# A change to a kernel

A Trainium2 kernel in raw Bass. Each change is traced through the code before it is run; then its result is given, and at the end why.

## The inputs

From the reference program:

~~~python
D_MODEL = 1024
BATCH = 1
SEQ = 256
DEPTH = 1
CTX_LEN = 256
GRID_W = 64
D_FOURIER = D_MODEL // 2
FOURIER_GROUPS = 4
FOURIER_GROUP_DIM = D_FOURIER // FOURIER_GROUPS
D_REC = D_MODEL - D_FOURIER
REC_HEADS = 4
REC_HEAD_DIM = D_REC // REC_HEADS
CHUNK = 64
SUB_CHUNK = 16
N_EXPERTS = 16
EC_CAPACITY_FACTOR = 2
D_EXPERT = 2816
NORM_EPS = 1e-6
D_IN = D_FOURIER + 5 * D_REC
N_ADA = 6
HEAD_DIM = 64
N_ATTN_HEADS = (D_MODEL // 2) // HEAD_DIM
ATTN_WIDTH = N_ATTN_HEADS * HEAD_DIM
MOBA_BLOCK = 256
MOBA_TOPK = 3
Q_CHUNK = 128
SGU_WIDTH = D_MODEL // 2
N_SGU_GROUPS = 8
SGU_GROUP_DIM = SGU_WIDTH // N_SGU_GROUPS
SGU_CHUNK = 128
D_FF = 4 * D_MODEL
N_MOD = 6
IN_WIDTH = 3 * ATTN_WIDTH + 2 * SGU_WIDTH + 2 * D_MODEL
EPS = 1e-6
_first_inputs = second_inputs
_narrow_inputs = second_inputs
DEPTH_3 = 2
N_ATT_HEADS = 8
ATT_WIDTH = N_ATT_HEADS * HEAD_DIM
N_CONV_GROUPS = 8
CONV_WIDTH = 512
MIX_WIDTH = ATT_WIDTH + CONV_WIDTH
IN_COLS = 4 * ATT_WIDTH + 4 * CONV_WIDTH
def setup_inputs(seed=0):
    out = dict(first_inputs(seed))
    for name, value in second_inputs(seed + 1).items():
        if name != "x":
            out[name + "_2"] = value
    for name, value in third_inputs(seed + 2).items():
        if name != "x":
            out[name + "_3"] = value
    return out
def setup_inputs(seed=0):
    import zlib
    import numpy as np
    out = dict(_drawn_inputs(seed))
    spreads = {}
    factors = {'ctx': 2.885,
     'c_ctx': 3.389,
     'g_mix': 4.074,
     'lb_logits': 3.625,
     'g_rec': 7.449,
     'g_ffn': 3.747,
     'b_ada_3': 8.0,
     'pre_norm_g_3': 7.95,
     'rel_bias_3': 8.0,
     'post_norm_g_3': 8.0}
    for name, (base, spread) in spreads.items():
        noise = np.random.default_rng([zlib.crc32(name.encode()), seed]).standard_normal(out[name].shape)
        drawn = base * np.exp(spread * noise) if base else spread * noise
        out[name] = jnp.asarray(drawn.astype(out[name].dtype))
    for name, factor in factors.items():
        out[name] = (out[name] * factor).astype(out[name].dtype)
    return out
~~~

## The kernel

This version passes the check below. Parts that the changes do not touch are left out, as marked.

~~~python
from contextlib import ExitStack
import numpy as np
import concourse.bass as bass
from concourse import mybir
F32 = mybir.dt.float32
F32R = mybir.dt.float32r
I32 = mybir.dt.int32
ALU = mybir.AluOpType
ACT = mybir.ActivationFunctionType
AX_X = mybir.AxisListType.X
P = 128
T = 256
NT = T // P
D = 1024
KD = D // P
EPS = 1e-6
HEADS = 4
EXPERTS = 16
SLOTS = 2 * T // EXPERTS
F_EXP = 2816
CG = 4
# ... lines 22 to 33 left out
LEVELS = 8
VECTORS = [("c", 8), ("c_ctx", 8), ("c_2", 8), ("c_3", 8), ("b_ada", 48), ("g_mix", 8), ("lb_logits", 16),
           ("g_rec", 4), ("g_ffn", 8), ("g_final", 8), ("b_ada_2", 48), ("g_mix_2", 8), ("g_ffn_2", 8),
           ("g_final_2", 8), ("b_ada_3", 48), ("pre_norm_g_3", 16), ("post_norm_g_3", 16), ("conv_w_3", 24)]
VCOL = {}
_at = 0
for _n, _k in VECTORS:
    VCOL[_n] = _at
# ... lines 42 to 48 stand in the diff
    CCOL[_n] = (_at, _k)
    _at += _k
NCONST = _at
def constants():
    out = np.zeros((P, NCONST), np.float32)
    def put(name, a):
        at, k = CCOL[name]
        out[:, at:at + k] = np.asarray(a).reshape(P, k)
# ... lines 57 to 68 left out
    put("slots", np.broadcast_to(np.arange(1, SLOTS + 1), (P, SLOTS)))
    lv = np.zeros((P, LEVELS, P))
    for n in range(LEVELS - 1):
        m = 1 << n
        a, b = i[:, None], i[None, :]
# ... lines 74 to 79 stand in the diff
                 * np.float32(8)).astype(np.int32)
    bucket = np.where(off > 0, 16, 0) + np.where(n < 8, n, np.minimum(large, 15))
    count = sum(((n <= w // 2) & (n % d == 0)).astype(int) for w, d in ((128, 1), (512, 4), (2048, 16)))
    offsets = np.zeros((33, 512), np.float32)
    offsets[bucket, np.arange(off.size)] = 1.0
# ... lines 85 to 100 left out
EARLY = 5
# ... lines 102 to 122 left out
        self.last = [None] * SLOTS_ALL
        self.before = {}
# ... lines 125 to 138 left out
        both = (at, at + 1) if pair else (at,)
        self.before[u] = sorted({self.last[i] for i in both} - {None})
# ... lines 141 to 157 left out
        self.splits.append(dict(u=u, col=col, w=w, done=done))
        return len(self.splits) - 1
    def dense(self, cols, kinds, turned=(), after=lambda i: None, flips=(), spare=(), order=None, pieces_of=None):
# ... lines 161 to 205 left out
def build(nc, inp, scratch, out):
# ... lines 207 to 212 left out
    ada.append([plan.unit(at=spare)])
    out1 = plan.dense(D, lambda n: ["cat"], after=lambda i: ada[4].append(plan.unit(at=spare)) if i == 0 else None)
# ... lines 215 to 232 left out
        proj2.append(dict(u=u, c0=c0, w=w, items=[
            plan.block(u, n == ns[-1] and s == 1, n=n, col=n * P - c0, src=s) for s in (0, 1) for n in ns]))
# ... lines 235 to 252 left out
        ff2.append(dict(us=us, c0=c0, w=w, at=at, items=[it for it, _ in at[-1]]))
# ... lines 254 to 260 left out
    with ctx:
        sems = {}
        def S(name):
            if name not in sems:
                sems[name] = ctx.enter_context(nc.semaphore(name))
            return sems[name]
# ... lines 267 to 275 left out
        X = sb("X", [P, KD, T])
# ... lines 277 to 280 left out
        mod = sb("mod", [P, 6, 24])
        modc = sb("modc", [P, 24])
        scl = sb("scl", [P, 8, 8])
        rs = sb("rs", [P, HEADS * T])
        small = sb("small", [P, 64])
        WR = sb("WR", [P, KD, EXPERTS])
        cols = sb("cols", [P, 8, KD])
        shx = sb("shx", [P, KD, 2])
        tail = sb("tail", [P, 776 + 1024])
        TMP = tail[:, 0:3 * UCOL].rearrange("p (a b) -> p a b", a=3)
# ... lines 291 to 301 left out
        ps = ctx.enter_context(nc.psum_tensor("ps", [P, 8, 512], F32))
# ... lines 303 to 312 left out
        def C(name):
            at, k = CCOL[name]
            return const[:, at:at + k]
        ident, ones = C("ident"), C("ones")
        def V(name, n=0, k=1):
            return vec[:, VCOL[name] + n:VCOL[name] + n + k]
        K1 = 1024
        SQ = ar(0, KD, T)
        XN = ar(2 * K1, KD, T)
        H = ar(4 * K1, KD, T)
        CTX = ar(6 * K1, KD, T)
        HC = ar(8 * K1, KD, T)
# ... lines 325 to 352 left out
        SEL = ar(7 * K1, NT, EXPERTS, SLOTS)
        XCUR = over("dft_feat", 0, KD, SLOTS)
        PGCUR = over("dft_feat", 256, T)
        HIDT = over("dft_feat", 512, FC, SLOTS)
        WORK = over("levels", 0, T)
        MASK = over("levels", 256, T)
        POS = over("levels", 512, T)
        PGRAW = over("levels", 768, NT, CG * SLOTS)
# ... lines 361 to 366 stand in the diff
        POST = rs[:, 544:576].rearrange("p (t e) -> p t e", t=NT)
        ONE = rs[:, 576:832]
        RELB = ar(22 * K1 + 512, ATT, P // ATT)
# ... lines 370 to 409 left out
        X_HI = x_parts[:, 0:2 * K1].rearrange("p (k t) -> p k t", k=KD)
        X_LO = x_parts[:, 2 * K1:4 * K1].rearrange("p (k t) -> p k t", k=KD)
        C_HI = ctx_parts[:, 0:2 * K1].rearrange("p (k t) -> p k t", k=KD)
# ... lines 413 to 436 left out
        def _(sp):
            def used(u):
                name, n = plan.used[u]
                sp.wait_ge(S(name), n)
            def load(u, dst, src):
                for b in plan.before[u]:
                    used(b)
                sp.dma_start(dst, src).then_inc(w_ready[plan.where[u]], 16)
# ... lines 445 to 456 left out
            sp.dma_start(X[:], inp["xT"]).then_inc(S("x_in"), 16)
            sp.dma_start(vec[:], inp["vec"]).then_inc(S("vec_in"), 16)
            sp.dma_start(const[:, 0:2 * P], inp["const"][:, 0:2 * P]).then_inc(S("small_in"), 16)
            sp.dma_start(CTX, inp["ctxT"]).then_inc(S("x_in"), 16)
            sp.dma_start(REL[0:33, :], inp["rel"]).then_inc(S("rel_in"), 16)
            sp.dma_start(OFFS[0:33, :], inp["offsets"]).then_inc(S("rel_in"), 16)
# ... lines 463 to 465 left out
            def thirds_until(item):
                while third_at[0] < len(THIRD_AT) and (third_at[0] < len(THIRD1) or
# ... lines 468 to 471 left out
                    if n >= len(THIRD1):
                        sp.wait_ge(S("first_used"), n - len(THIRD1) + 1)
                    sp.dma_start(THIRD1[n % len(THIRD1)], inp["w_ada"][0][k * P:(k + 1) * P, c0:c0 + 1024]).then_inc(
                        S(f"first_in{n % len(THIRD1)}"), 16)
                    third_at[0] += 1
            def after_in1(i):
                if i >= RING - 1:
                    thirds_until(used_item[i - RING + 1])
                if i == 2:
                    sp.dma_start(const[:, 2 * P:], inp["const"][:, 2 * P:]).then_inc(S("const_in"), 16)
                    sp.dma_start(WF, inp["w_fourier"][0].rearrange("g c d -> c g d")).then_inc(S("late_in"), 16)
                    sp.dma_start(WR[:], inp["w_router"][0].rearrange("(k p) e -> p k e", p=P)).then_inc(S("late_in"), 16)
# ... lines 484 to 492 left out
            wide = [inp[n].rearrange("a e (p k) f -> (a e) p (k f)", p=P) for n in ("w_exp_gate", "w_exp_up")]
# ... lines 494 to 503 left out
            def load_half(i, h):
                _, first, _, at = EXPERT[i]
                before = [b for j, *b in halves if j == i]
                if before and before[0][h] is not None:
                    used(before[0][h])
                sp.dma_start(SPACE[at][:, UNIT * h:UNIT * h + F_EXP], rows_of(0, i, first + h, 1)).then_inc(
                    S(f"half{i}"), 16)
            sp.wait_ge(S("kt"), 4)
            load_half(0, 1)
            load_ada(4, range(1))
            sp.wait_ge(S("level"), LEVELS + 1)
            load_half(1, 1)
            sp.wait_ge(S("qk_ready"), LEVELS)
            sp.wait_ge(S("bias_stored"), 16 * ATT)
            load_half(2, 1)
            sp.wait_ge(S("s0"), 2)
            load_half(1, 0)
            sp.wait_ge(S("o_done"), HEADS)
            load_half(0, 0)
            load_ada(4, range(1, 2))
            sp.wait_ge(S("x_split"), 3 * KD)
# ... lines 525 to 527 left out
            load_ada(4, range(3, 4))
            used(out1[-1]["u"])
            load_ada(4, range(4, EARLY))
# ... lines 531 to 537 stand in the diff
                for i in range(EXP_UNITS):
                    if e > 0 or i >= FIRST_CYCLE:
                        load_expert(e, i)
            first = in2[0]
            for b in plan.before[first["u"]]:
# ... lines 543 to 552 left out
            for g in proj2:
                dst = slot(g["u"], 2, 4, g["w"])
# ... lines 555 to 560 left out
            def load_thirds(which):
                for n in which:
                    k, c = divmod(n, THIRDS)
                    if n >= len(THIRD):
                        sp.wait_ge(S("third_used"), n - len(THIRD) + 1)
                    sp.dma_start(THIRD[n % len(THIRD)], w_third[k * P:(k + 1) * P, 1024 * c:1024 * c + 1024]).then_inc(
# ... lines 567 to 574 left out
            for c in range(0, KD, 2):
                sp.wait_ge(S("x_final"), c + 2)
                sp.dma_start(out[:, c:c + 2, :], X[:, c:c + 2, :]).then_inc(S("stored"), 16)
            sp.wait_ge(S("stored"), 16 * KD // 2)
        @block.tensor
        def _(pe):
            def unit_ready(u):
                pe.wait_ge(w_ready[plan.where[u]], plan.ready[u])
            def count(ins, name):
                ins.then_inc(S(name), 1)
            def ada_unit(p, kc):
                u = ada[p][kc]
                unit_ready(u)
                first, last = (0, KD - 1) if p != 4 else (0, EARLY - 1) if kc < EARLY else (EARLY, KD - 1)
                if kc == first and p > 0:
                    pe.wait_ge(S("rows_out"), p if kc < EARLY else LATE)
                for i in range(2):
                    for j in range(CG):
                        at = ADA_J * j + ADA_J // 2 * i
                        m = pe.matmul(ps[32 * j:32 * j + 32, 6 + i, 0:ADA_J // 2], conds[:, kc, :],
                                      slot(u, ADA_PASS)[:, at:at + ADA_J // 2], start=(kc == first),
                                      stop=(kc == last), skip_group_check=True)
                count(m, "unit_used")
# ... lines 598 to 665 left out
            def dense_blocks(units, src, first, after=lambda i: None, ready="x_split", each=lambda k, i: None,
                             order=range(KD)):
                for gi, g in enumerate(units):
# ... lines 669 to 677 left out
                    for it in g["items"]:
# ... lines 679 to 685 left out
                        bank = it["bank"]
# ... lines 687 to 716 left out
            sums = [0, 0]
            def column_sums(two):
                sums[0] += KD - 1
                pe.wait_ge(S("sum1"), sums[0])
                m = pe.matmul(ps[:, 5, 0:T], ones, SQ[:, 0, :], start=True, stop=True)
                if two:
                    sums[1] += KD
                    pe.wait_ge(S("sum2"), sums[1])
                    m = pe.matmul(ps[:, 5, T:2 * T], ones, SUM2, start=True, stop=True)
                norms[0] += 1
                count(m, "summed")
# ... lines 728 to 732 left out
            norms = [0]
# ... lines 734 to 768 left out
            pe.wait_ge(S("evacuated"), in1[-1]["items"][-1]["b"] + 1)
            todo = [(2, k) for k in range(KD)] + [(3, k) for k in range(KD)]
            def fill(k):
                for _ in range(k):
                    if todo:
                        p, kc = todo.pop(0)
# ... lines 775 to 792 left out
            pe.wait_ge(S("late_in"), 32)
# ... lines 794 to 805 left out
            for n in range(LEVELS):
# ... lines 807 to 820 left out
                else:
                    for h in range(HEADS):
                        for d in range(2):
                            m = pe.matmul(ps[:, base + d, P * h:P * h + P], KG[:, 4 * d + h, P * d:P * d + P],
                                          QG[:, 4 * d + h, P * (1 - d):P * (1 - d) + P], start=True, stop=True,
                                          skip_group_check=True)
# ... lines 827 to 836 left out
                if n >= 6:
# ... lines 838 to 841 left out
                    for g in range(4):
                        for t in range(NT):
                            m = pe.matmul(ps[:, 5, P * g:P * g + P], KT[:, t, 4 * i + g, :], VC[:, t, P * g:P * g + P],
# ... lines 845 to 850 stand in the diff
                for t in range(NT):
                    pe.matmul(ps[:, h, 0:T], VT[:, t, P * h:P * h + P], AT[:, t, h, :], start=(t == 0), stop=False)
                for d in range(2):
                    m = pe.matmul(ps[:, h, 0:T], S0[:, 4 * d + h, :], QG[:, 4 * d + h, :], start=False, stop=(d == 1))
                count(m, "o_done")
# ... lines 856 to 860 left out
            count(m, "o_summed")
            ada_unit(4, 0)
            pe.wait_ge(S("o_diagonal"), 1)
            for t in range(NT):
# ... lines 865 to 894 stand in the diff
                                  start=(t == 0), stop=(t == NT - 1))
            count(m, "x_first")
            def turn_gates(e):
# ... lines 898 to 910 left out
            def beside_first(i):
                if i == 0:
                    turn(4)
                if i == GATED:
                    pe.wait_ge(S("mod_ready"), 5)
            def expert(e, each=lambda i: None, more=True, later=1):
                pe.wait_ge(S("xcur"), e + 1)
                pe.wait_ge(S("hid_done"), e + 1)
                def landed(i):
# ... lines 920 to 922 left out
                    pe.wait_ge(w_ready[EXPERT[i][3]], e * (16 * 2) + plan.ready[exp0 + EXP_UNITS * later + i] - later * 16 * 2)
                for i, (what, first, n, at) in enumerate(EXPERT):
# ... lines 925 to 930 left out
                    for r in range(n):
# ... lines 932 to 938 left out
                        bank = 0 if what == "gate" else 2
                        for h in range(2):
                            for j in range(CG):
                                a = pitch * r + FJ * j + FJ // 2 * h
                                m = pe.matmul(ps[32 * j:32 * j + 32, bank + h, 0:FJ // 2], XCUR[:, k, :],
                                              SPACE[at][:, a:a + FJ // 2], start=(k == 0), stop=(k == KD - 1),
                                              skip_group_check=True)
# ... lines 946 to 951 left out
                if more:
                    pe.wait_ge(S("xcur"), e + 2)
# ... lines 954 to 965 left out
            rest = raised_dense(in2, True)
            heads_done = [0]
            def attention(rest, units, QA, KA):
                for _ in range(QKV):
                    next(rest)
                def scores(c):
                    n = heads_done[0] + 2 * c
                    if c == 0:
                        pe.wait_ge(S("evacuated"), out_by(units, 7))
# ... lines 975 to 991 left out
                def values(c):
# ... lines 993 to 998 left out
                    for kt in range(NT):
                        for i in range(2):
                            m = pe.matmul(ps[64 * i:64 * i + 64, 7, 0:T], VA[:, kt, P * c + 64 * i:P * c + 64 * i + 64],
                                          PT[:, i, T * kt:T * kt + T], start=(kt == 0), stop=(kt == 1),
                                          skip_group_check=True)
# ... lines 1004 to 1050 left out
            for i, g in enumerate(ff2):
                for b, u in enumerate(g["us"]):
                    lo = slot(u, KD, g["w"], of=ring_lo)
                    pe.wait_ge(S("ff_split"), KD * (b + 1))
                    for it, (_, s) in zip(g["items"], g["at"][b]):
                        pe.wait_ge(S("w_split"), s + 1)
                        if b == 0:
                            pe.wait_ge(S("evacuated"), it["b"] - 3)
# ... lines 1059 to 1074 left out
        def _(act):
            made = {}
            def link(ins, name):
                made[name] = made.get(name, 0) + 1
                ins.then_inc(S(name), 1)
                act.wait_ge(S(name), made[name])
            def mark(ins, name):
                made[name] = made.get(name, 0) + 1
                ins.then_inc(S(name), 1)
# ... lines 1084 to 1105 left out
            def evacuate(it, dst, func=ACT.Copy, scale=1.0):
# ... lines 1107 to 1109 left out
                src = ps[:, it["b"] % 4, 0:T]
                if it.get("turned"):
                    src = ps[:, it["b"] % 4, :].rearrange("p (t n) -> p t n", t=NT)
                mark(act.activation(dst, src, func, scale=scale), "evacuated")
            raised = [0]
            def evacuate_scaled(it, dst, func=ACT.Identity, scale=1.0):
# ... lines 1116 to 1119 left out
                mark(act.activation(dst, TMP[:, it["b"] % 3, 0:T], func, scale=scale,
                                    bias=TMP[:, it["b"] % 3, at:at + 1]), "evacuated")
# ... lines 1122 to 1125 left out
            def roots(two, units=None):
                if units is not None:
                    high_parts(units[0]["items"][0]["s"] + HI + 1, group[0])
                root_no[0] += 1
                act.wait_ge(S("mean_square"), root_no[0])
                mark(act.activation(rs[:, 0:T], rs[:, 0:T], ACT.Sqrt), "rooted")
                if units is not None:
# ... lines 1133 to 1162 stand in the diff
                           vec[:, 0:32].rearrange("p (c k) -> p c k", c=4), ACT.Silu).then_inc(S("conds_ready"), 1)
            act.wait_ge(S("lb_sub"), 1)
            mark(act.activation(small[:, 16:32], small[:, 0:16], ACT.Exp), "lb_exp")
            root()
            root()
# ... lines 1168 to 1173 left out
            def bias_row(h):
                r = P // ATT
                act.dma_start(scratch[h:h + 1, 0:P * 512].rearrange("a (r c j) -> (a r) c j", r=r, j=512)[:, :, 0:511],
                              BROW[r * h:r * h + r, 0:511].unsqueeze(1).broadcast_to([r, ATT, 511])).then_inc(S("bias_stored"), 16)
            def high_modulated(which, c):
                src, dst = ((H, X_HI), (HC, C_HI))[which]
                act.wait_ge(S("h_chunk"), KD * which + c + 1)
                mark(act.activation(dst[:, c, :], src[:, c, :], ACT.Copy), "x_high")
# ... lines 1182 to 1188 stand in the diff
                    n, lat = it["n"], it["src"] == "lat"
                    if n < 4:
                        evacuate(it, U[:, n, :])
# ... lines 1192 to 1230 left out
            act.preload_act_table(ACT.Sqrt)
            act.wait_ge(S("o_mean"), 1)
            mark(act.activation(rs[:, 0:NT * HEADS], rs[:, 0:NT * HEADS], ACT.Sqrt), "o_rooted")
            for g in out1:
                for it in g["items"]:
# ... lines 1236 to 1255 stand in the diff
                act.wait_ge(S("hid_done"), e + 1)
                act.activation(SIL, ps[:, 0:2, 0:FJ // 2], ACT.Silu).then_inc(S("sil"), 1)
            def gates_out(e):
# ... lines 1259 to 1268 stand in the diff
                act.activation(YE, ps[:, 4, 0:T], ACT.Copy).then_inc(S("ye"), 1)
# ... lines 1270 to 1276 stand in the diff
            group[0] = "out2"
            act.wait_ge(S("unit_used"), pe0 + EXPERTS * EXP_UNITS - 3)
            high_parts(starts["in2"] + 1)
            result(EXPERTS - 1)
# ... lines 1281 to 1312 left out
            def gating_norm(h):
                if h == 3:
                    act.wait_ge(S("evacuated"), flipped_by(in2, "vs"))
# ... lines 1316 to 1322 left out
            def softmax_exp(rest, units, between=lambda h: None):
                def exp(n):
                    act.wait_ge(S("row_max"), n + 1)
                    for t in range(NT):
                        mark(act.activation(SC[:, n % 2, T * t:T * t + T], SC[:, n % 2, T * t:T * t + T], ACT.Exp,
                                            bias=small[:, 48 + 2 * (n % 2) + t:49 + 2 * (n % 2) + t],
# ... lines 1329 to 1388 left out
            for l in range(LAYERS3):
# ... lines 1390 to 1422 left out
                for g in out3[l]:
                    if g is out3[l][-1]:
                        act.preload_act_table(ACT.Sqrt)
                    for it in g["items"]:
# ... lines 1427 to 1430 left out
                        mark(act.activation(MIX3[:, n, :], ps[:, it["b"] % 4, 0:T], ACT.Copy,
                                            scale=col(MIX_COL + l, n)), "evacuated")
                roots(False)
        @block.vector
        def _(dve):
            made = {}
            def link(ins, name="dve_step"):
                made[name] = made.get(name, 0) + 1
                ins.then_inc(S(name), 1)
                dve.wait_ge(S(name), made[name])
            def waits(name, n):
                dve.wait_ge(S(name), n)
            tt, ts, stt = dve.tensor_tensor, dve.tensor_scalar, dve.scalar_tensor_tensor
            norms = [0]
            split_next = [0]
            group = ["out1"]
            def low_parts(end, group_end=None):
                while split_next[0] < min(end, starts[group_end or group[0]]):
                    s = split_next[0]
                    c = plan.splits[s]
                    at = slice(c["col"], c["col"] + P)
                    waits("w_high", s + 1)
                    tt(slot(c["u"], KD, c["w"], of=ring_lo)[:, :, at], slot(c["u"], KD, c["w"])[:, :, at],
# ... lines 1454 to 1460 stand in the diff
            def normalise(src, dst=XN, then=lambda c: None, chunks=True):
                norms[0] += 1
                k = norms[0]
                if before:
                    waits(*before.pop())
                waits("summed", k)
                r = rs[:, 0:T]
                link(ts(r, ps[:, 5, 0:T], 1.0 / D, EPS, ALU.mult, ALU.add), "mean_square")
                waits("rooted", k)
                link(dve.reciprocal(r, r))
                for c in range(KD + 2 if chunks else 0):
                    if c < KD:
                        link(tt(dst[:, c, :], src[:, c, :], r, ALU.mult), "normed")
                    if c >= 2:
                        then(c - 2)
# ... lines 1476 to 1479 left out
            def low_modulated(c, x=H, hi=X_HI, lo=X_LO):
                split_no[0] += 1
                waits("x_high", split_no[0])
# ... lines 1483 to 1487 left out
            def scale_columns(gain, plus_one=None, times=None):
                scales[0] += 1
                a = scl[:, scales[0] % 8, :]
                if times is not None:
                    link(tt(a, gain, times, ALU.mult), "scale_ready")
                elif plus_one is None:
# ... lines 1494 to 1504 stand in the diff
            def mod_in(p):
                waits("turned", p + 1)
                bias = [V("b_ada", 0, 24), V("b_ada", 24, 24), V("b_ada_2", 0, 24), V("b_ada_2", 24, 24),
                        V("b_ada_3", 0, 24), mod[:, 4, :], V("b_ada_3", 24, 24)][p]
                k = 24
                if p == 0:
                    k = 16
                    bias = bias[:, 0:k]
                v = ps[:, 4, 0:4 * k].rearrange("p (q j c) -> p j q c", q=k // CG, j=CG)
                bias = bias.rearrange("p (j q) -> p j q", j=CG)
# ... lines 1515 to 1520 left out
            def mark(ins, name):
                made[name] = made.get(name, 0) + 1
                ins.then_inc(S(name), 1)
            def add_to(a, third, k, c, name, n, buffers, before):
# ... lines 1525 to 1527 left out
                else:
                    waits(name + "_used", before[0])
# ... lines 1530 to 1538 left out
            def add_square(c, gain2=None):
# ... lines 1540 to 1544 left out
                if c > 0:
                    if c > 1:
                        waits("sum1", made["sum1"])
# ... lines 1548 to 1566 left out
            def row_roots(two, units=None):
# ... lines 1568 to 1570 left out
                waits("summed", norms[0])
# ... lines 1572 to 1578 left out
                waits("rooted", norms[0])
# ... lines 1580 to 1630 left out
            def modulate_chunk(which, c):
                src, dst = ((XN, H), (CTX, HC))[which]
                shift, scale = shift_scale[which]
# ... lines 1634 to 1658 left out
            waits("evacuated", in1[-1]["items"][-1]["b"] + 1)
# ... lines 1660 to 1712 left out
            for h in range(HEADS):
                waits("o_done", h + 1)
                link(dve.tensor_copy(O[:, h, :], ps[:, h, 0:T]))
                link(tt(SQ[:, h, :], O[:, h, :], O[:, h, :], ALU.mult), "o_squared")
# ... lines 1717 to 1722 stand in the diff
            link(tt(ROOTS, ident.unsqueeze(1).broadcast_to(full), root.unsqueeze(2).broadcast_to(full), ALU.mult),
                 "o_diagonal")
            waits("o_spread", 1)
            o = O.rearrange("p h (t x) -> p t h x", t=NT)
            link(tt(o, o, ps[:, 4:6, :].rearrange("p t (h x) -> p t h x", h=HEADS), ALU.mult))
# ... lines 1728 to 1741 stand in the diff
                link(ts(AFF[:, t, :], AFF[:, t, :], small[:, 38 + t:39 + t], None, ALU.mult),
                     "dve_step" if t == 0 else "aff")
            waits("aff_turned", 1)
            work, mask, pos, one = WORK[0:16, :], MASK[0:16, :], POS[0:16, :], ONE[0:16, :]
            link(dve.tensor_copy(work, ps[0:16, 5, 0:T]))
            for _ in range(SLOTS // 8):
                link(dve.max(small[0:16, 0:8], work))
                link(dve.match_replace(work, small[0:16, 0:8], work, -1.0))
            link(ts(mask, work, 0.0, None, ALU.is_lt))
            link(dve.tensor_tensor_scan(pos, one, mask, 0.0, ALU.mult, ALU.add))
            link(tt(pos, pos, mask, ALU.mult), "pos")
# ... lines 1753 to 1761 stand in the diff
            moe = MOE.rearrange("p (j i) t -> p j (i t)", j=CG)
            with dve.Fori(0, EXPERTS - 1) as e:
                waits("sil", e + 1)
                waits("unit_used", e * EXP_UNITS + (pe0 + LIFTED))
# ... lines 1766 to 1771 stand in the diff
            group[0] = "out2"
            for c in range(KD):
                link(stt(X[:, c, :], MOE[:, c, :], mod[:, 1, 16 + c:17 + c], X[:, c, :], ALU.mult, ALU.add))
            link(dve.memset(rs[:, T:UCOL], 1.0))
            raised_scale(S_IN2, V("g_mix_2", 0, 8), mod[:, 2, 8:16], V("g_final", 0, 8), GF2_IN2)
            raised_scale(S_FF1, V("g_ffn_2", 0, 8), mod[:, 3, 8:16])
            waits("sil", EXPERTS)
            waits("unit_used", pe0 + EXPERTS * EXP_UNITS - EXP_UNITS + LIFTED)
            link(tt(HID.rearrange("p (i f) -> p i f", i=2), SIL, ps[:, 2:4, 0:FJ // 2], ALU.mult), "hid_last")
            dve.transpose(HIDT, HID.rearrange("p (q c) -> p c q", c=FC)).then_inc(S("hid_t"), 1)
            waits("unit_used", pe0 + EXPERTS * EXP_UNITS - 3)
            raised_shift(mod[:, 2, 0:8])
            low_parts(starts["in2"] + 2)
            waits("scattered", EXPERTS + 1)
# ... lines 1786 to 1795 left out
            for c in range(1, KD):
                if c > 1:
                    waits("sum1", made["sum1"])
# ... lines 1799 to 1871 left out
            softmax(in2, lambda h: C("causal"), lambda c: dve.tensor_copy(AO[:, c, :], ps[:, 7, 0:T]),
                    gating_values, "g_final")
# ... lines 1874 to 1941 left out
            for l in range(LAYERS3):
# ... lines 1943 to 1957 left out
                def convolve(h):
                    if h == 5:
                        waits("zp_zero", 1)
                        waits("evacuated", out_by(in3[l], 27))
# ... lines 1962 to 1994 left out
                waits("evacuated", out3[l][-1]["items"][-1]["b"] + 1)
# ... lines 1996 to 2009 left out
        def _(pool):
            made = {}
            def link(ins, name="pool_step"):
                made[name] = made.get(name, 0) + 1
                ins.then_inc(S(name), 1)
                pool.wait_ge(S(name), made[name])
            pool.wait_ge(S("lb_ready"), 1)
            pool.wait_ge(S("first_used"), len(THIRD_AT))
            pool.wait_ge(S("evacuated"), in1[-1]["items"][-1]["b"] + 1)
# ... lines 2019 to 2024 left out
            for n in range(LEVELS):
# ... lines 2026 to 2028 left out
                for d in range(2):
                    v = KGC[:, 4 * d:4 * d + 4, :].rearrange("p g (b two m) -> p (g b) two m", two=2, m=m)[:, :, d, :]
                    tot = pair[:, 2 * nb * d:2 * nb * d + 2 * nb, 1 - d]
                    link(pool.tensor_tensor(v, v, tot.unsqueeze(2).broadcast_to([P, 2 * nb, m]), ALU.mult),
                         "kgc_ready" if n == LEVELS - 1 and d == 1 else "pool_step")
                if n < LEVELS - 1:
# ... lines 2035 to 2040 stand in the diff
            def gates_of(e):
                pool.tensor_copy(AFFCUR, AFF[:, :, e]).then_inc(S("aff_cur"), 1)
                pool.wait_ge(S("aff_cur"), e + 1)
                pool.tensor_tensor(PGRAW.rearrange("p t (j s) -> p t j s", j=CG),
                                   SELCUR.unsqueeze(2).broadcast_to(full),
# ... lines 2046 to 2050 left out
            pool.tensor_copy(SELCUR, later[:, :, 0, :]).then_inc(S("sel_cur"), 1)
            with pool.Fori(1, EXPERTS - 1) as e:
                pool.wait_ge(S("gates"), e)
                pool.wait_ge(S("gathered"), e)
                gates_of(e)
                pool.tensor_copy(SELCUR, later[:, :, e, :]).then_inc(S("sel_cur"), 1)
            pool.wait_ge(S("gates"), EXPERTS - 1)
            pool.wait_ge(S("sel_cur"), EXPERTS - 1)
            gates_of(EXPERTS - 1)
            pool.wait_ge(S("evacuated"), out_by(in3[0], 0))
            link(pool.memset(ZP, 0.0), "zp_zero")
def kernel(**inputs):
# ... lines 2063 to 2084 left out
    inp = {n: nc.dram_tensor("in_" + n, v.shape, mybir.dt.from_np(v.dtype), kind="ExternalInput").ap()
# ... lines 2086 to 2091 left out
~~~

## The check

Each version is built for the chip and then run in the instruction-level simulator with its race detector on. The run must end, and the outputs must be finite and agree with the reference within bounds. A version can fail by a data race, a semaphore race, a deadlock, NaN or inf, wrong values, a read of memory that it has not written, or a refusal by the build. The simulator fills memory that was never written with NaN and refuses most reads of bytes that still belong to an earlier tile.

## Change 1, to the kernel above

~~~diff
--- before.py
+++ after.py
@@ -42,7 +42,8 @@
     _at += _k
 NVEC = _at
 CONSTS = [("ident", 128), ("ones", 128), ("dft_feat", 256), ("dft_cos", 512), ("dft_sin", 512),
-          ("causal", 512), ("tri", 128), ("slots", 32), ("levels", LEVELS * 128)]
+          ("causal", 512), ("tri", 128), ("slots", 32), ("levels", LEVELS * 128),
+          ("comb", 128), ("digit", 8), ("octet", 8)]
 CCOL = {}
 _at = 0
 for _n, _k in CONSTS:
@@ -74,6 +75,9 @@
         lv[:, n] = (a // (2 * m) == b // (2 * m)) & (a // m != b // m)
     lv[:, LEVELS - 1] = np.eye(P)
     put("levels", lv)
+    put("comb", i[:, None] // KD == i[None, :] % (P // KD))
+    put("digit", i[:, None] % KD == np.arange(KD)[None, :])
+    put("octet", i[:, None] // (P // KD) == np.arange(KD)[None, :])
     off = np.arange(-(T - 1), T)
     n = np.abs(off)
     large = 8 + (np.log(np.maximum(n, 1).astype(np.float32) / np.float32(8)) / np.float32(np.log(128.0))
@@ -361,6 +365,13 @@
         SIL = tail[:, 0:FJ].rearrange("p (a b) -> p a b", a=2)
         HID = tail[:, FJ:2 * FJ]
         YE = tail[:, 2 * FJ:2 * FJ + 256]
+        ROW_RT, ROW_R = small[:, 46:46 + NT], small[:, 48:48 + NT]
+        W_SHIFT = tail[:, 0:P].rearrange("p (k e) -> p k e", k=KD)
+        SPREAD = tail[:, P:2 * P].rearrange("p (k c) -> p k c", k=KD)
+        PICKED = tail[:, 2 * P:3 * P].rearrange("p (c k) -> p c k", k=KD)
+        WIDE = tail[:, 1664:1680].rearrange("p (k c) -> p k c", k=KD)
+        LOGIT_BIAS = tail[:, 1680:1696]
+        NARROW = tail[:, 1696:1712]
         SELCUR = rs[:, 832:832 + NT * SLOTS].rearrange("p (t s) -> p t s", t=NT)
         AFFCUR = rs[:, 896:896 + NT]
         AFF = rs[:, 512:544].rearrange("p (t e) -> p t e", t=NT)
@@ -531,7 +542,6 @@
             load_expert(0, 5)
             load_half(3, 1)
             load_half(4, 1)
-            sp.wait_ge(S("h_turned"), 1)
             load_expert(0, 6)
             load_half(4, 0)
             for e in range(EXPERTS):
@@ -845,6 +855,12 @@
                                           start=(t == 0), stop=(t == 1))
                     count(m, "s0")
                 fill(2 if n < LEVELS - 1 else 0)
+            pe.wait_ge(S("router_in"), 1)
+            pe.matmul(ps[:, 4, 2 * P:3 * P], C("comb"), SPREAD.rearrange("p k c -> p (k c)"), start=True, stop=True,
+                      skip_group_check=True)
+            m = pe.matmul(ps[:, 4, 3 * P:3 * P + EXPERTS], ones, W_SHIFT[:, 0, :], start=True, stop=True,
+                          skip_group_check=True)
+            count(m, "router_laid")
             pe.wait_ge(S("level_out"), LEVELS + 1)
             pe.wait_ge(S("s0_out"), 2)
             for h in range(HEADS):
@@ -865,30 +881,40 @@
                 m = pe.matmul(ps[:, 4 + t, :], ones, ROOTS[:, HEADS * t:HEADS * t + HEADS, :], start=True, stop=True)
             count(m, "o_spread")
             dense(out1, after=lambda i: ada_unit(4, 1) if i == 0 else None)
-            column_sums(False)
-            for kc in range(2, EARLY - 1):
-                ada_unit(4, kc)
-            for k in range(KD):
-                pe.wait_ge(S("modulated"), k + 1)
-                for t in range(NT):
-                    m = pe.matmul(ps[:, 4 + t, 0:16], H[:, k, P * t:P * t + P], WR[:, k, :],
-                                  start=(k == 0), stop=(k == KD - 1))
-            count(m, "logits")
+            last = {it["n"]: it["b"] for g in out1 for it in g["items"]}
+            def logits(which):
+                for k in which:
+                    pe.wait_ge(S("evacuated"), last[k] + 1)
+                    for t in range(NT):
+                        m = pe.matmul(ps[:, 4 + t, 0:EXPERTS], X[:, k, P * t:P * t + P], WR[:, k, :],
+                                      start=(k == 0), stop=(k == KD - 1))
+                return m
+            def turn_x(t):
+                for k in range(KD):
+                    m = pe.transpose(ps[:, 2 * t + k // 4, P * (k % 4):P * (k % 4) + P], X[:, k, P * t:P * t + P], ident)
+                count(m, "x_turned")
+            logits(range(KD // 2))
+            sums[0] += KD - 1
+            pe.wait_ge(S("sum1"), sums[0])
             for t in range(NT):
-                for k in range(KD):
-                    m = pe.transpose(ps[:, 2 * t + k // 4, P * (k % 4):P * (k % 4) + P], H[:, k, P * t:P * t + P], ident)
-            count(m, "h_turned")
+                m = pe.matmul(ps[:, 3, t:t + 1], SQ[:, 0, P * t:P * t + P], ones[:, 0:1], start=True, stop=True)
+            norms[0] += 1
+            count(m, "summed")
+            count(logits(range(KD // 2, KD)), "logits")
+            turn_x(0)
             pe.wait_ge(S("aff"), 1)
             for t in range(NT):
                 m = pe.transpose(ps[0:16, 5, P * t:P * t + P], AFF[:, t, :], ident)
             count(m, "aff_turned")
-            ada_unit(4, EARLY - 1)
+            for kc in range(2, EARLY):
+                ada_unit(4, kc)
+            turn_x(1)
             pe.wait_ge(S("pos"), 1)
             for t in range(NT):
                 m = pe.transpose(ps[:, 5, 16 * t:16 * t + 16], POS[0:16, P * t:P * t + P], ident[0:16, 0:16])
             count(m, "pos_turned")
-            pe.wait_ge(S("sel"), 1)
-            pe.wait_ge(S("h_tok"), 4)
+            pe.wait_ge(S("sel_first"), 2)
+            pe.wait_ge(S("x_tok"), 4)
             for c in range(KD):
                 for t in range(NT):
                     m = pe.matmul(ps[:, 3, SLOTS * c:SLOTS * c + SLOTS], HTOK[:, t, P * c:P * c + P], SEL[:, t, 0, :],
@@ -1133,30 +1159,12 @@
                     high_parts(units[0]["items"][0]["s"] + HI + 2, group[0])
                 if two:
                     mark(act.activation(R_FIRST, R_FIRST, ACT.Sqrt), "rooted_first")
-            norm_no = [0]
             root_no = [0]
             def root():
                 root_no[0] += 1
                 act.preload_act_table(ACT.Sqrt)
                 act.wait_ge(S("mean_square"), root_no[0])
                 mark(act.activation(rs[:, 0:T], rs[:, 0:T], ACT.Sqrt), "rooted")
-            def modulate(dst, shift, src=XN, rooted=False, high=None):
-                norm_no[0] += 1
-                k = norm_no[0]
-                if not rooted:
-                    root()
-                act.wait_ge(S("scale_ready"), k)
-                a = k % 8
-                for c in range(KD):
-                    act.wait_ge(S("normed"), KD * (k - 1) + c + 1)
-                    if shift is None:
-                        mark(act.activation(dst[:, c, :], src[:, c, :], ACT.Copy, scale=scl[:, a, c:c + 1]), "scaled")
-                    else:
-                        mark(act.activation(dst[:, c, :], src[:, c, :], ACT.Identity, scale=scl[:, a, c:c + 1],
-                                            bias=shift[:, c:c + 1]), "modulated")
-                        if high is not None:
-                            mark(act.activation(high[:, c, :], src[:, c, :], ACT.Identity, scale=scl[:, a, c:c + 1],
-                                                bias=shift[:, c:c + 1]), "x_high")
             act.wait_ge(S("vec_in"), 16)
             act.wait_ge(S("conds_zero"), 1)
             act.activation(conds[:, :, 0:4].rearrange("p k c -> p c k"),
@@ -1182,7 +1190,6 @@
             high_parts(starts["in1"] + 3)
             for c in range(KD):
                 high_modulated(0, c)
-            norm_no[0] += 2
             done = 0
             for g in in1:
                 for it in g["items"]:
@@ -1236,20 +1243,20 @@
                     high_parts(it["s"] + HI, group[0])
                     act.wait_ge(S("evacuated"), it["b"] + 1)
                     mark(act.activation(SQ[:, it["n"], :], X[:, it["n"], :], ACT.Square), "x_squared")
-            modulate(H, mod[:, 1, 0:8])
+            root_no[0] += 1
+            act.wait_ge(S("mean_square"), root_no[0])
+            mark(act.activation(ROW_RT, ROW_RT, ACT.Sqrt), "rooted")
             act.preload_act_table(ACT.Exp)
             act.wait_ge(S("logit_max"), 1)
             for t in range(NT):
                 mark(act.activation(AFF[:, t, :], AFF[:, t, :], ACT.Exp, bias=small[:, 40 + t:41 + t],
                                     accum_out=small[:, 42 + t:43 + t]), "aff_exp")
-            act.wait_ge(S("h_turned"), 1)
             for t in range(NT):
+                act.wait_ge(S("x_turned"), t + 1)
                 for i in range(2):
                     n = P // 2
                     mark(act.activation(HTOK[:, t, :].rearrange("p (k x) -> p k x", k=KD)[:, :, n * i:n * i + n],
-                                        ps[:, 2 * t + i, :].rearrange("p (x k) -> p k x", k=KD), ACT.Copy), "h_tok")
-            act.wait_ge(S("x_first"), 1)
-            mark(act.activation(XCUR, ps[:, 3, 0:KD * SLOTS].rearrange("p (k s) -> p k s", k=KD), ACT.Copy), "xcur")
+                                        ps[:, 2 * t + i, :].rearrange("p (x k) -> p k x", k=KD), ACT.Copy), "x_tok")
             rows_out(4)
             def gate(e):
                 act.wait_ge(S("unit_used"), e * EXP_UNITS + (pe0 + GATED))
@@ -1259,10 +1266,6 @@
                 act.wait_ge(S("gates"), e + 1)
                 act.wait_ge(S("scattered"), e + 1)
                 act.activation(PGCUR, ps[:, 6, 0:T], ACT.Copy).then_inc(S("pgcur"), 1)
-            def gathered_out(e):
-                act.wait_ge(S("gathered"), e + 1)
-                act.activation(XCUR, ps[:, 5, 0:KD * SLOTS].rearrange("p (k s) -> p k s", k=KD),
-                               ACT.Copy).then_inc(S("xcur"), 1)
             def result(e):
                 act.wait_ge(S("unit_used"), e * EXP_UNITS + (pe0 + EXP_UNITS))
                 act.wait_ge(S("scattered"), e + 1)
@@ -1270,7 +1273,6 @@
             with act.Fori(0, EXPERTS - 1) as e:
                 gate(e)
                 gates_out(e)
-                gathered_out(e)
                 result(e)
             gate(EXPERTS - 1)
             gates_out(EXPERTS - 1)
@@ -1454,7 +1456,7 @@
                        w_hi[:, s % HI, :, :].bitcast(F32), ALU.subtract).then_inc(S("w_split"), 1)
                     split_next[0] += 1
             before = []
-            modulations = {"modulated": 0, "scaled": 0}
+            modulations = {"scaled": 0}
             squares = [0]
             def square(c, src):
                 link(tt(SQ[:, c, :], src[:, c, :], src[:, c, :], ALU.mult), "squared")
@@ -1494,11 +1496,6 @@
                     link(dve.tensor_copy(a, gain), "scale_ready")
                 else:
                     link(stt(a, plus_one, 1.0, gain, ALU.add, ALU.mult), "scale_ready")
-            def rms(src, gain, plus_one=None, times=None, by="modulated", then=lambda c: None):
-                scale_columns(gain, plus_one, times)
-                modulations[by] += KD
-                normalise(src, then=then)
-                before.append((by, modulations[by]))
             def final_square(c):
                 waits("scaled", modulations["scaled"] - KD + c + 1)
                 square(c, X)
@@ -1717,6 +1714,12 @@
             waits("o_summed", 1)
             root = rs[:, 0:NT * HEADS]
             link(ts(root, ps[:, 5, 0:NT * HEADS], 1.0 / P, EPS, ALU.mult, ALU.add), "o_mean")
+            waits("router_laid", 1)
+            picked = [P, 2 * KD, KD]
+            link(tt(PICKED, ps[:, 4, 2 * P:3 * P].rearrange("p (c k) -> p c k", k=KD),
+                    C("octet").unsqueeze(1).broadcast_to(picked), ALU.mult))
+            link(dve.tensor_reduce(WIDE.rearrange("p k c -> p (k c)"), PICKED, AX_X, ALU.add))
+            link(dve.tensor_copy(LOGIT_BIAS, ps[:, 4, 3 * P:3 * P + EXPERTS]))
             waits("o_rooted", 1)
             link(dve.reciprocal(root, root))
             full = [P, NT * HEADS, P]
@@ -1728,14 +1731,24 @@
             for h in range(HEADS):
                 link(stt(CAT[:, HEADS + h, :], O[:, h, :], V("g_rec", h), SG[:, h, :], ALU.mult, ALU.mult))
                 split(CAT, HEADS + h)
+            tokens = [P, KD, SLOTS]
+            def gathered(bank):
+                return ps[:, bank, 0:KD * SLOTS].rearrange("p (k s) -> p k s", k=KD)
+            def scale_picked(bank):
+                link(tt(XCUR, gathered(bank), WIDE[:, :, 0:1].broadcast_to(tokens), ALU.mult), "x_scaled")
+                link(tt(XCUR, XCUR, WIDE[:, :, 1:2].broadcast_to(tokens), ALU.add), "xcur")
             residual(out1, mod[:, 0, 16:24])
-            rms(X, V("g_ffn", 0, 8), mod[:, 1, 8:16])
+            link(dve.memset(ONE[0:16, :], 1.0))
+            norms[0] += 1
+            waits("summed", norms[0])
+            link(ts(ROW_RT, ps[:, 3, 0:NT], 1.0 / D, EPS, ALU.mult, ALU.add), "mean_square")
+            waits("rooted", norms[0])
+            link(dve.reciprocal(ROW_R, ROW_RT))
             waits("logits", 1)
-            waits("modulated", KD)
-            link(dve.tensor_copy(AFF, ps[:, 4:6, 0:16]), "logits_read")
+            for t in range(NT):
+                link(stt(AFF[:, t, :], ps[:, 4 + t, 0:EXPERTS], ROW_R[:, t:t + 1], LOGIT_BIAS, ALU.mult, ALU.add))
             link(dve.tensor_reduce(small[:, 38:40], AFF, AX_X, ALU.max))
             link(ts(small[:, 40:42], small[:, 38:40], -1.0, None, ALU.mult), "logit_max")
-            link(dve.memset(ONE[0:16, :], 1.0))
             waits("aff_exp", 2)
             link(dve.reciprocal(small[:, 38:40], small[:, 42:44]))
             for t in range(NT):
@@ -1753,9 +1766,19 @@
             waits("pos_turned", 1)
             link(dve.tensor_copy(POST, ps[:, 5, 0:32].rearrange("p (t e) -> p t e", t=NT)))
             for t in range(NT):
-                link(tt(SEL[:, t, :, :], POST[:, t, :].unsqueeze(2).broadcast_to([P, EXPERTS, SLOTS]),
-                        C("slots").unsqueeze(1).broadcast_to([P, EXPERTS, SLOTS]), ALU.is_equal),
-                     "dve_step" if t == 0 else "sel")
+                mark(ts(SEL[:, t, 0, :], C("slots"), POST[:, t, 0:1], ROW_R[:, t:t + 1], ALU.is_equal, ALU.mult),
+                     "sel_first")
+            for t in range(NT):
+                link(ts(AFF[:, t, :], AFF[:, t, :], ROW_RT[:, t:t + 1], None, ALU.mult))
+            rest = [P, EXPERTS - 1, SLOTS]
+            for t in range(NT):
+                later = SEL[:, t, 1:, :]
+                link(tt(later, POST[:, t, 1:].unsqueeze(2).broadcast_to(rest),
+                        C("slots").unsqueeze(1).broadcast_to(rest), ALU.is_equal))
+                if t == 0:
+                    waits("x_first", 1)
+                    scale_picked(3)
+                link(ts(later, later, ROW_R[:, t:t + 1], None, ALU.mult), "dve_step" if t == 0 else "sel")
             dve.sem_inc(S("hid_done"), 1)
             link(dve.memset(MOE, 0.0), "acc_done")
             mod_in(4)
@@ -1766,6 +1789,10 @@
                 tt(HID.rearrange("p (i f) -> p i f", i=2), SIL, ps[:, 2:4, 0:FJ // 2], ALU.mult).then_inc(S("hid_done"), 1)
                 waits("hid_done", e + 2)
                 dve.transpose(HIDT, HID.rearrange("p (q c) -> p c q", c=FC)).then_inc(S("hid_t"), 1)
+                waits("gathered", e + 1)
+                tt(XCUR, gathered(5), WIDE[:, :, 0:1].broadcast_to(tokens), ALU.mult).then_inc(S("x_scaled"), 1)
+                waits("x_scaled", e + 2)
+                tt(XCUR, XCUR, WIDE[:, :, 1:2].broadcast_to(tokens), ALU.add).then_inc(S("xcur"), 1)
                 waits("scattered", e + 2)
                 tt(moe, moe, ps[:, 4:8, :], ALU.add).then_inc(S("acc_done"), 1)
                 waits("acc_done", e + 2)
@@ -2035,6 +2062,19 @@
                     o = nxt[n % 2][:, 0:4 * nb]
                     link(pool.tensor_tensor(o, pair[:, :, 0], pair[:, :, 1], ALU.mult))
                     cur = o
+            pool.wait_ge(S("late_in"), 32)
+            pool.wait_ge(S("mod_ready"), 2)
+            scale, shift = NARROW[:, 0:KD], NARROW[:, KD:2 * KD]
+            link(pool.tensor_copy(shift, mod[:, 1, 0:KD]))
+            link(pool.tensor_scalar(scale, mod[:, 1, KD:2 * KD], 1.0, None, ALU.add))
+            link(pool.tensor_tensor(scale, scale, V("g_ffn", 0, KD), ALU.mult))
+            wide = [P, KD, EXPERTS]
+            link(pool.tensor_tensor(W_SHIFT, WR, shift.unsqueeze(2).broadcast_to(wide), ALU.mult))
+            link(pool.tensor_tensor(WR, WR, scale.unsqueeze(2).broadcast_to(wide), ALU.mult))
+            for k in (4, 2, 1):
+                link(pool.tensor_tensor(W_SHIFT[:, 0:k, :], W_SHIFT[:, 0:k, :], W_SHIFT[:, k:2 * k, :], ALU.add))
+            link(pool.tensor_tensor(SPREAD, NARROW.unsqueeze(1).broadcast_to([P, KD, 2 * KD]),
+                                    C("digit").unsqueeze(2).broadcast_to([P, KD, 2 * KD]), ALU.mult), "router_in")
             pool.wait_ge(S("sel"), 1)
             later = SEL[:, :, 1:, :]
             full = [P, NT, CG, SLOTS]
~~~

### Trace

1. Hunks in order.
 - Constants `comb` (128), `digit` (8) and `octet` (8) go after `levels`, with their `put` calls.
 - New views: `ROW_RT` and `ROW_R` in `small` 46:50; `W_SHIFT`, `SPREAD`, `PICKED` in `tail` 0:384; `WIDE`, `LOGIT_BIAS`, `NARROW` in `tail` 1664:1712.
 - SP loses its wait on `h_turned` before `load_expert(0, 6)`.
 - PE adds two matmuls into bank 4 (`router_laid`). Logits now come from `X`, row sums go to bank 3, and `X` is turned in two halves.
 - ACT loses `modulate`, the first `xcur` copy and `gathered_out`.
 - DVE gets `WIDE`, `LOGIT_BIAS`, row roots, a scaled `SEL` and both `XCUR` writes, and loses `rms`.
 - Pool scales `WR` and builds `SPREAD` (`router_in`).

2. Constants and `over` views. The new names come last, so `over("levels", 768, ...)` still ends at 1024 columns. `const[:, 2 * P:]` loads them. Growth is 144 × 4 = 576 bytes per partition; no total can be formed.

3. `tail` spans. FJ = 2816/4 = 704. SIL is 0:704, HID 704:1408, YE 1408:1664, WIDE 1664:1680, LOGIT_BIAS 1680:1696, NARROW 1696:1712, and the tensor ends at 1800. WIDE survives the printed expert buffers. SIL is first written after `hid_done`, after PICKED is consumed. `ROOTS` holds 8 × 128 = 1024 columns and is written after WIDE. Its placement is left out, so an overlap cannot be shown or excluded.

4. Is the feature permutation right? HTOK takes "(x k)" to "k x", so after gathering, partition p in chunk c holds feature 8p+c. In NARROW that feature sits at partition 8(p%16)+c, column p//16.
 - SPREAD[q, d, c'] = NARROW[q, c'] where q%8 = d. `comb` is 1 where q//8 = p%16. The product at p is NARROW[8(p%16)+d, c'] at flat index 16d+c'.
 - Reading it as (c k) with k=8 gives outer index 2d+j and inner index the octet. `octet` picks p//16, and the reduce leaves flat 2d+j, which is WIDE[:, d, j]. With scale in NARROW 0:8, j=0 is scale and j=1 is shift. For p=17, d=3: feature 139 = 128+11, partition 8·1+3 = 11, column 1. It matches.

5. Router algebra. Pool copies shift from `mod[:, 1, 0:KD]` and makes (1+scale)·g_ffn, the slices the old code used. W_SHIFT is formed from the unscaled WR before WR is scaled in place. The folds at k = 4, 2, 1 leave the sum in W_SHIFT[:, 0, :], and `ones` sums over partitions. AFF = X·WR'·ROW_R + bias equals the old logits up to rounding. Pool operands are all SBUF, each step is linked, and WR's load is covered by `late_in` 32.

6. Does Pool see `digit` landed? Pool waits on `late_in`, not visibly on `const_in`; by the Trainium skill's DMA page, sharing a queue does not order completions. Lines inside Pool's level loop are left out, so an indirect wait can be neither confirmed nor denied.

7. Bank 4 at the router matmuls. PE waits only `router_in`; columns 256:400 are written. DVE reads them after `router_laid`, before `o_diagonal`, and PE waits for `o_diagonal` before writing banks 4 and 5 again. An earlier DVE reader of bank 4 is `mod_in`. The place of `mod_in(3)` and the level `base` are left out, so this remains a risk. Each router group is a single matmul, so the second `start=True` clears only bits, not data, by the Trainium skill's PSUM page.

8. Logits and the row sum. `logits(range(4))` waits `evacuated` last[k]+1 and opens banks 4 and 5. The sum matmul writes bank 3, so the open groups keep their bits. `sum1` follows all eight squares, which follow all eight residual reads of banks 0-3. `SQ[:, 0, P*t:...]` as stationary against one column of ones gives a [128,1] sum per token, as ROW_RT needs. `turn_x(0)` takes banks 0 and 1. `turn_x(1)` takes 2 and 3 after `aff`, which follows DVE's read of bank 3. `aff_turned` writes bank 5 after `aff`, after the logits are read. DVE raises `mean_square` once, ACT raises `rooted` once, and both counters step by one.

9. Does removing `h_turned` free a buffer too early? SQ is still read by the sum matmul, and unit 6's place is not printed. SP first runs `load_ada(4, range(4, EARLY))`. The pass-4 units printed are `plan.unit(at=spare)`, and `load` waits for `plan.before[u]`, the slot's last holder. The load of kc=4 is not shown to wait for kc=3; `load_half(3, 1)` and `load_half(4, 1)`, which stand before `load_expert(0, 6)` and wait by `used` for their slots' last holders, likely wait for kc=2 and kc=3 to be used. PE now runs kc=3 inside `for kc in range(2, EARLY)`, after `aff_turned`, after SQ was read. H and XN have no new writer in this phase. The moved loop replaces the removed wait, given that these two halves wait for kc=2 and kc=3.

10. Could that move deadlock? SP stalls at `load_half(3, 1)` until PE uses kc=2. PE reaches kc=2 after `aff`, which needs only DVE, ACT and PE work already fed by out1 units and WR. No cycle appears.

11. First tokens. `sel_first` reaches 2 by two `mark`s; `ts` takes two fp32 pointer scalars, which share a dtype as the Trainium skill requires. `x_tok` reaches 4, so banks 0-3 are read before `x_first` writes bank 3. DVE reads bank 3 in `scale_picked(3)`, and PE waits `xcur` 1 before expert 0 writes it.

12. Gates. AFF is multiplied by ROW_RT after `aff_turned`, and SEL carries ROW_R, so gate times selection is unchanged. Expert 0's SEL, scaled in `sel_first`, is covered too. Pool waits `sel`, last in DVE's sequence, and each earlier write was linked or followed by linked work; the unwaited `sel_first` marks precede several linked instructions on DVE's FIFO.

13. The Fori loop. `x_scaled` is 1 before it. At e=0 it becomes 2 and is awaited as 2; at e=7 it is 9 against 9; at e=14 it is 16 against 16. `xcur` goes 1, then 2 at e=0 and 16 at e=14; PE asks e+2. Bank 5 is read by the first `tt`, which the second waits for, so `xcur` protects it before the scatter writes. DVE waits `gathered` after sending `hid_t`, so the down matmuls are fed. ACT formerly waited `gathered` before `result`, so the gather does not need this expert's scatter. No cycle shows.

14. Dropped counters. `modulated`, `norm_no`, `logits_read`, `h_tok` and `h_turned` have no remaining printed waiter. `scales` advances once less, and the printed raised scales use fixed names.

15. Weighing. No printed line gives a certain fault. The riskiest new access is the expert load that no longer waits for the turn; `load_half`'s wait by `used` with `for kc in range(2, EARLY)` closes it. What remains are bank 4 before `level_out`, the ordering of `digit`, and the unseen neighbours of `tail`. The forecast is a pass.

Verdict before the run: it passes the check (chance of passing: 69 in 100).

### Result

The version failed with a data race.

~~~text
PsumBankConflict: PSUM bank conflict (core 0): DVE READ(ps) and the earlier PE WRITE(ps) both use PSUM bank 4, partitions 0-31, and nothing orders them: the earlier instruction is PE instruction #1279 and engine DVE is only synchronized with PE instructions through #1269.
Prior Instruction I-2309 :  PE Matmult out=[dt.float32@ps_set+2432:[[4096, 128], [1, 16]]] in=[dt.float32@tail_set:[[1800, 128], [1, 16]], dt.float32@const_set+128:[[3376, 128], [1, 128]]] start_tensor_calc=True stop_tensor_calc=True tile_size=(128, 128) tile_position=(0, 0)  update:S[router_laid]++1
Current Instruction I-11004 : DVE TensorTensor wait:S[turned]>=4 out=[dt.float32@mod_set+72:[[144, 128], [1, 24]]] in=[dt.float32@ps_set+2050:[[4096, 128], [4, 4], [16, 6]], dt.float32@vec_set+148:[[300, 128], [1, 24]]] op=AluOpType.add  update:S[mod_ready]++1
~~~

## Why change 1 failed

Another version passed the same check. Against the failing version:

~~~diff
--- before.py
+++ after.py
@@ -856,6 +856,7 @@
                     count(m, "s0")
                 fill(2 if n < LEVELS - 1 else 0)
             pe.wait_ge(S("router_in"), 1)
+            pe.wait_ge(S("mod_ready"), 4)
             pe.matmul(ps[:, 4, 2 * P:3 * P], C("comb"), SPREAD.rearrange("p k c -> p (k c)"), start=True, stop=True,
                       skip_group_check=True)
             m = pe.matmul(ps[:, 4, 3 * P:3 * P + EXPERTS], ones, W_SHIFT[:, 0, :], start=True, stop=True,
~~~

The message names the pair. PE's `ones` by `W_SHIFT[:, 0, :]` matmul writes `ps` from offset 2432, which is 4·512 + 384, so bank 4, columns 384 to 399. DVE's add inside `mod_in(3)` reads from 2050, bank 4, columns 2 to 94, and writes `mod_set+72`, the slice `mod[:, 3, :]`. It waits only `turned>=4`, a PE signal; the message says DVE knows PE through #1269, while the matmul is #1279.

In the other direction PE waited only `router_in`. Pool raises that after `pool.wait_ge(S("mod_ready"), 2)`, so the printed chain ends at the second modulation. Passes 2 and 3 come from `todo` during the level loop and are turned into `mod` later. PE may therefore write bank 4 while DVE still reads it.

The repair's `pe.wait_ge(S("mod_ready"), 4)` is a cure: the reported add itself raises `mod_ready` on completion. In the passing base the next printed bank 4 write, the `ROOTS` matmul, stands behind `o_diagonal`, a later DVE signal.

The deciding rule is in the message and in the Trainium skill's PSUM page: accesses are kept apart by bank and quadrant, and disjoint columns do not help. A chip could be harmed (not run): overlap raises `PSUM_COLLISION` and corrupts the read.

The trace in hindsight. Step 7 reached the place and let it go. It named `mod_in(3)` as a possible earlier reader of bank 4, noted that "PE waits only `router_in`", and then left it as "a risk" because the call's position was unprinted. It never followed `router_in` back to its source. Three printed lines would have shown the gap: Pool's `pool.wait_ge(S("mod_ready"), 2)`, `todo` with passes 2 and 3 served by `fill` in the level loop, and `v = ps[:, 4, 0:4 * k]` in `mod_in`. No printed wait carried DVE's third and fourth modulations to the new matmuls. The `o_diagonal` wait discussed there protects only later writes.

Step 15 then called the expert load the riskiest access and forecast a pass because no printed line gives a "certain fault", although it listed bank 4 as open and had no line that closed it. The open point of step 6, `digit` against `const_in`, stands unchanged in the passing version; that version's simulator pass speaks for it.

To carry over. When a change adds PE writes to a PSUM bank that another engine also reads, trace the new instruction's wait back to the count it really guarantees and compare it with every reader of that bank still pending, even at disjoint columns.
